# A change to a kernel

A Trainium2 kernel in Tile. Each change is traced through the code before it is run; then its result is given, and at the end why.

## The inputs

From the reference program:

~~~python
D_MODEL = 1024
BATCH = 1
SEQ = 256
DEPTH = 2
N_A_LAYERS = DEPTH // 2
N_B_LAYERS = DEPTH - N_A_LAYERS
MLSTM_HEADS = 4
MLSTM_INNER = 2 * D_MODEL
MLSTM_HEAD_DIM = MLSTM_INNER // MLSTM_HEADS
CONV_WIDTH = 4
MLSTM_CHUNK = 128
ATTN_HEADS = 16
ATTN_HEAD_DIM = D_MODEL // ATTN_HEADS
MOBA_BLOCK = 256
MOBA_TOPK = 3
MOBA_QCHUNK = 32
N_EXPERTS = 16
N_GROUPS = 4
EXPERTS_PER_GROUP = N_EXPERTS // N_GROUPS
MOE_TOPK = 2
D_FF_EXPERT = 512
MOE_ROW_BLOCK = 256
DEEPNORM_ALPHA = (2.0 * DEPTH) ** 0.25
DEEPNORM_BETA = (8.0 * DEPTH) ** -0.25
LN_EPS = 1e-5
N_MOD_PER_LAYER = 6
kernel_name = 'hybrid_mlstm_moba_groupmoe'
~~~

The reference program's inputs, by name, type and shape:

~~~text
x: float32 [1, 256, 1024]
c: float32 [1, 1024]
w_ada: float32 [1024, 14336]
b_ada: float32 [14336]
ln_g: float32 [2, 2, 1024]
ln_b: float32 [2, 2, 1024]
a_w_in: float32 [1, 1024, 4096]
a_conv_w: float32 [1, 4, 2048]
a_conv_b: float32 [1, 2048]
a_wq: float32 [1, 4, 512, 512]
a_wk: float32 [1, 4, 512, 512]
a_wv: float32 [1, 4, 512, 512]
a_w_if: float32 [1, 2048, 8]
a_b_if: float32 [1, 8]
a_gn_g: float32 [1, 2048]
a_skip: float32 [1, 2048]
a_w_out: float32 [1, 2048, 1024]
b_w_kv: float32 [1024, 2048]
b_wq: float32 [1, 1024, 1024]
b_wo: float32 [1, 1024, 1024]
moe_w_router: float32 [1024, 16]
moe_b_router: float32 [16]
moe_w_gate: float32 [2, 16, 1024, 512]
moe_w_up: float32 [2, 16, 1024, 512]
moe_w_down: float32 [2, 16, 512, 1024]
~~~

## The kernel

This version passes the check below. Parts that the changes do not touch are left out, as marked.

~~~python
from collections import deque
from contextlib import ExitStack
import numpy as np
import concourse.bass as bass
import concourse.tile as tile
from concourse import mybir
F32 = mybir.dt.float32
F32R = mybir.dt.float32r
BF16 = mybir.dt.bfloat16
I32 = mybir.dt.int32
AF = mybir.ActivationFunctionType
OP = mybir.AluOpType
AX = mybir.AxisListType
PSUM = bass.MemoryType.PSUM
P = 128
D = 1024
S = 256
NT = S // P
KD = D // P
DI = 2048
KI = DI // P
NH = 4
DH = DI // NH
AH = 16
E = 16
NG = 4
SLOTS = 64
ALPHA = (2.0 * 2) ** 0.25
EPS = 1e-5
RING = 10
RING2 = 11
EXTRA = 4
RATE = (0.9, 1.3, 0.9)
ON_PE = (2, 4, 12, 6)
WA = 3
WB = 3
AHEAD = 100
FIRST = 300
QZ = 3
LO_TAGS = ("yh", "yl", "aT", "shared")
SMALL = 1
LATE = 2
WARM = 5, 4
PIN = True
S0 = 1
GROUPS = 3
START = dict(p=(1, "P"), P=(0, "P"), v=(1, "V"), V=(0, "V"))
LOW = (), (2,), (2,), (2,)
SEQ = "dddvVd1xsd0dss", "dddvVd1xsd0dss", "dddvVd1xsd0dss"
FILL = 8, 4, 14
LEAD = 1, 4
PE_ORDER = 1, 0, 4, 3, 2
LAST = (0, 256), (256, 256), (512, 256), (768, 256)
PAST = 4
AT = 2, 6
BACC = dict(dynamic_dma_scratch_size=1024)
BIG = 1e30
def _columns(groups):
    at, span, o = {}, [], 0
    for g, names in enumerate(groups):
        o0 = o
        for n, w in names:
            at[n] = (g, o - o0, w)
            o += w
        span.append((o0, o - o0))
    return at, span, o
PC, PC_SPAN, NPC = _columns(((("c", KD), ("bada", 112), ("lng", 32), ("lnb", 32), ("wr", KD * E), ("br", E)),
                             (("cb", KI), ("gn", KI), ("skip", KI), ("cw", 4 * KI), ("wif", KI * 8), ("bif", 2))))
CS, CS_SPAN, NCS = _columns(((("ident", P), ("sel4", 1), ("iota", SLOTS), ("selr", E)),
                             (("hide", S), ("before", P), ("self", 12)), (("dist", 384),)))
def constants():
    a = np.zeros((P, NCS), np.float32)
    p = np.arange(P)[:, None]
    f = np.arange(P)[None, :]
    def put(name, v):
        g, o, w = CS[name]
        o += CS_SPAN[g][0]
        a[:, o:o + w] = v
    put("ident", np.eye(P))
    tri = np.where(p <= f, 0.0, BIG)
    put("hide", np.concatenate([tri, np.zeros((P, P))], 1))
    dd = (p - f).astype(np.float64)
    put("dist", np.concatenate([np.where(dd >= 0, dd, BIG), dd + P, np.where(dd >= 0, dd, BIG)], 1))
    put("before", (p < f))
    put("iota", np.arange(SLOTS)[None, :])
    put("sel4", p % 32 == 0)
    m = np.zeros((P, 12))
    for g in range(4):
        for j in range(4):
            m[32 * g + j, j] = 1
            m[32 * g + 4 + j, 4 + j] = 1
    put("self", m)
    m = np.zeros((P, E))
    for g in range(4):
        for j in range(E):
            m[32 * g + j, j] = 1
    put("selr", m)
    return a
class Ordered:
    pinned = False
    def __init__(self, tc, engine):
        self.tc, self.engine = tc, engine
    def __getattr__(self, name):
        f = getattr(self.engine, name)
        if not Ordered.pinned:
            return f
        def g(*a, **kw):
            return self.tc.keep_in_program_order(f(*a, **kw))
        return g
class Blocks:
    def __init__(self, parts):
        self.parts = parts
    def __getitem__(self, key):
        p, k, n = key
        size = self.parts[0].shape[1]
        i, j = (k, k + 1) if isinstance(k, int) else (k.start, k.stop)
        assert (j - 1) // size == i // size
        return self.parts[i // size][p, i % size if isinstance(k, int) else slice(i % size, (j - 1) % size + 1), n]
def body(tc, **aps):
    with ExitStack() as ctx:
        _body(ctx, tc, **aps)
def _body(ctx, tc, x, w_ada, a_w_in, a_wq, a_wk, a_wv, a_w_out, b_w_kv, b_wq, b_wo, moe_w_gate, moe_w_up,
          moe_w_down, pc, rows, cst, out):
    nc = tc.nc
    V, A, T = [Ordered(tc, e) for e in (nc.vector, nc.scalar, nc.tensor)]
    G = nc.gpsimd
    keep = ctx.enter_context(tc.tile_pool(name="keep", bufs=1))
    small = ctx.enter_context(tc.tile_pool(name="small", bufs=2))
    ring = ctx.enter_context(tc.tile_pool(name="ring", bufs=RING * 2))
    psA = ctx.enter_context(tc.tile_pool(name="psA", bufs=4, space=PSUM))
    psB = ctx.enter_context(tc.tile_pool(name="psB", bufs=4, space=PSUM))
    def bankA(name):
        return psA.tile([P, 512], F32, tag="A", name=name)
    def bankB(name):
        return psB.tile([P, 512], F32, tag="B", name=name)
    cs = {0: keep.tile([P, CS_SPAN[0][1]], F32, name="cs")}
    pk = {0: keep.tile([P, PC_SPAN[0][1]], F32, name="pk")}
    xt = keep.tile([P, NT, D], F32, name="xt")
    rw = keep.tile([P, P], F32, name="rw")
    G.memset(rw, 0.0)
    nc.sync.dma_start(pk[0][:, 0:KD], pc[:, 0:KD])
    def load_x(q):
        nc.sync.dma_start(xt[:, :, 256 * q:256 * q + 256], x[:, 256 * q:256 * q + 256].rearrange("(t p) d -> p t d", p=P))
    def C(name):
        g, o, w = CS[name]
        return cs[g][:, o:o + w]
    def K(name):
        g, o, w = PC[name]
        return pk[g][:, o:o + w]
    def load_group(pool, tiles, spans, src, g, queue=A):
        o, w = spans[g]
        tiles[g] = pool.tile([P, w], F32, name=f"group{len(tiles)}_{w}")
        queue.dma_start(tiles[g], src[:, o:o + w])
    ident = C("ident")
    more, plan = deque(), deque()
    work = []
    count = [0]
    def pieces(name, *srcs):
        count[0] += 1
        srcs = [src.rearrange("(k p) n -> p k n", p=P) for src in srcs]
        _, k, n = srcs[0].shape
        m = min(1024 // n, k)
        parts = [[] for _ in srcs]
        for i in range(k // m):
            for z, src in enumerate(srcs):
                pool = ring
                if plan and plan[0]:
                    pool = more[0]
                    more.rotate(-1)
                plan.rotate(-1)
                parts[z].append(pool.tile([P, m, n], F32, tag="w", name=f"{name}_{z}{i}"))
                nc.sync.dma_start(parts[z][i], src[:, m * i:m * i + m, :])
        return [Blocks(v) for v in parts]
    def piece(name, src):
        return pieces(name, src)[0]
    def more_rings(stack, n, name, side=None, lead=0):
        new = [stack.enter_context(tc.tile_pool(name=f"{name}{i}", bufs=1, side=side, reuse_waits="tile")) for i in range(n)]
        more.extendleft(new if side is None else new[::-1])
        make_plan(lead)
        def end():
            for p in new:
                more.remove(p)
            make_plan(0)
        stack.callback(end)
    def make_plan(lead):
        plan.clear()
        if more:
            n, m = 2 * RING + len(more) - lead, len(more)
            plan.extend([0] * lead + [(i + 1) * m // n - i * m // n for i in range(n)])
    def room(name, n):
        return [ring.tile([P, 1024], F32, tag="w", name=f"{name}{i}") for i in range(n)]
    def cols(w, j, name):
        v = [piece(f"{name}_{i}", w[512 * i:512 * i + 512, 512 * j:512 * j + 512]) for i in range(2)]
        return lambda k: v[k // 4][:, k % 4:k % 4 + 2, :]
    def split(pool, src, name, dst=None, low=None):
        if dst is None:
            dst = pool.tile([P, 2, 2, 512], F32R, tag="whl", name=name)
        with tc.high_priority(AHEAD):
            A.copy(dst[:, 0], src)
            (low or V).tensor_tensor(dst[:, 1], src, dst[:, 0].bitcast(F32), op=OP.subtract)
        return [(dst[:, 0, i, :], dst[:, 1, i, :]) for i in range(2)]
    def split_to(hi, lo, src):
        A.copy(hi, src)
        V.tensor_tensor(lo, src, hi.bitcast(F32), op=OP.subtract)
    def mm3(ps, l, r, start, stop):
        T.matmul(ps, l[0], r[0], start=start, stop=False, skip_group_check=True)
        T.matmul(ps, l[0], r[1], start=False, stop=False, skip_group_check=True)
        T.matmul(ps, l[1], r[0], start=False, stop=stop, skip_group_check=True)
    def block_cm(banks, w, act, start, stop):
        for c in range(4):
            o = banks[c // 2][:, 256 * (c % 2):256 * (c % 2) + 256]
            mm3(o, tuple(v[:, P * c:P * c + P] for v in w), act, start and c % 2 == 0, stop)
    def dense_cm(pool, w, ks, act, banks, name, part=None):
        for i in range(0, len(ks), 2):
            if part is not None and i not in part:
                continue
            pump()
            ws = split(pool, w(ks[i]), f"{name}{ks[i]}")
            for z in range(2):
                if z:
                    pump()
                block_cm(banks, ws[z], act(i + z), i + z == 0, i + z == len(ks) - 1)
    def dense_tm(pool, w, ks, act, banks, name):
        for i in range(0, len(ks), 2):
            pump()
            ws = split(pool, w(ks[i]), f"{name}{ks[i]}")
            for z in range(2):
                if z:
                    pump()
                for t in range(NT):
                    mm3(banks[t], act(i + z, t), ws[z], i + z == 0, i + z == len(ks) - 1)
    mod = keep.tile([P, 14, KD], F32, name="mod")
    coef = keep.tile([P, 8, KD], F32, name="coef")
    csil = K("c")
    epsc = keep.tile([P, 1], F32, name="epsc")
    warm = keep.tile([P, 1], F32, name="warm")
    wr = keep.tile([P, KD * E + E], F32, name="wr")
    rb = keep.tile([P, 2 * E], F32, name="rb")
    G.memset(wr, 0.0)
    ones = keep.tile([P, 1], F32, name="ones")
# ... lines 241 to 244 left out
    gaterow = {}
    before = keep.tile([P, P], BF16, name="before")
    onesq = keep.tile([P, 1], BF16, name="onesq")
    G.memset(onesq, 1.0)
    def stay_warm(n, name):
        if n:
            ps = bankB(f"warm{name}")
        for _ in range(n):
            tc.keep_in_program_order(T.matmul(ps, onesq.to_broadcast([P, P]), onesq.to_broadcast([P, 512]), start=True, stop=True))
    def shared(name):
        return keep.tile([P, 512], F32, tag="shared", name=name)
    def is_gate(j):
        return j < 12 and j % 3 == 2
    def ada_load(j, hf, i):
        return piece(f"ada{j}_{hf}_{i}", w_ada[512 * i:512 * i + 512, D * j + 512 * hf:D * j + 512 * hf + 512])
    def ada_sum(j, hf, red, accs):
# ... lines 261 to 269 left out
        if not is_gate(j):
            mr = small.tile([P, 256], F32, tag="cv", name=f"mr{j}_{hf}")
# ... lines 272 to 281 left out
    def ada_columns(j, hf, mr):
        pt = bankB(f"adat{j}_{hf}")
        q = slice(64 * hf, 64 * hf + 64)
        for b in range(2):
            T.transpose(pt[:, 64 * b:64 * b + 64], mr[q, P * b:P * b + P], ident[q, q])
        k = 4 * hf
        V.tensor_tensor(mod[:, j, k:k + 4].rearrange("p (g b) -> p b g", b=2),
                        pt[:, 0:P].rearrange("p (b g z) -> p b g z", b=2, g=2)[:, :, :, 0],
                        K("bada")[:, 8 * j + k:8 * j + k + 4].rearrange("p (g b) -> p b g", b=2), op=OP.add)
    def ada_end(j, hf, red, accs, delay):
        mr = ada_sum(j, hf, red, accs)
        for _ in range(delay):
            yield 0
        if not is_gate(j):
            ada_columns(j, hf, mr)
    def ada_steps(j, hf, nacc=1, delay=8):
        acc = [work[0].tile([P, 512], F32, tag="adacc", name=f"adacc{j}_{hf}_{i}") for i in range(nacc)]
# ... lines 299 to 309 left out
        for _ in range(delay):
            yield 0
        yield from ada_end(j, hf, ones.to_broadcast([P, 32]), acc, delay // 4)
    def ada_pe(j, hf, delay=2):
        ps = bankB(f"adapp{j}_{hf}")
        for i in range(2):
            w = ada_load(j, hf, i)
            for k in range(4):
                T.matmul(ps[32 * k:32 * k + 32, :], csil[:, 4 * i + k:4 * i + k + 1].to_broadcast([P, 32]), w[:, k, :],
                         start=(i == 0), stop=(i == 1))
        pr = work[0].tile([P, 512], F32, tag="adacc", name=f"adapr{j}_{hf}")
        A.copy(pr, ps)
        yield 8
        for _ in range(delay):
            yield 0
        yield from ada_end(j, hf, C("sel4").to_broadcast([P, 32]), [pr], delay)
    def run_all(g):
        for _ in g:
            pass
# ... lines 329 to 331 left out
    def step(g):
        try:
            return next(g)
        except StopIteration:
            return None
    def pump():
        for p in list(tail):
            if step(p[1]) is None:
                tail.remove(p)
        rate[1] = min(rate[1] + rate[0], 4.0)
        while todo and rate[1] >= 1:
            r = step(todo[0][1])
            if r:
                rate[1] -= r
            else:
                tail.append(todo.popleft())
    def ada_all(js=range(14)):
        for q in (tail, todo):
            for p in [p for p in q if p[0] in js]:
                run_all(p[1])
                q.remove(p)
    def queue(js, r):
        rate[0] = r
        todo.extend((j, (ada_pe if j in ON_PE else ada_steps)(j, hf)) for j in js for hf in range(2))
    def gate_rows(j):
        gt = keep.tile([P, D], F32, tag="gate", name=f"gate{j}")
        for h in range(2):
            pg = bankB(f"adag{j}_{h}")
            for g in range(2):
                q = 2 * h + g
                T.matmul(pg[:, 256 * g:256 * g + 256], ident[:, 32 * q:32 * q + 1].to_broadcast([P, P]), gaterow[j],
                         start=True, stop=True)
            A.activation(gt[:, 512 * h:512 * h + 512], pg, AF.Identity, bias=ones)
        return gt
    def coefs(i, ln, jsh, ks=slice(0, KD)):
        sc = coef[:, 2 * i, :]
        sh = coef[:, 2 * i + 1, :]
        V.tensor_scalar(sc[:, ks], mod[:, jsh + 1, ks], 1.0, None, op0=OP.add)
        if ln is None:
            V.tensor_copy(sh[:, ks], mod[:, jsh, ks])
        else:
            V.tensor_tensor(sh, sc, K("lnb")[:, 8 * ln:8 * ln + 8], op=OP.mult)
            V.tensor_tensor(sh, sh, mod[:, jsh, :], op=OP.add)
            V.tensor_tensor(sc, sc, K("lng")[:, 8 * ln:8 * ln + 8], op=OP.mult)
        return sc, sh
    def before_moe(layer):
# ... lines 378 to 382 left out
        t = small.tile([P, 2, KD, E], F32, tag="cv", name=f"wrt{layer}")
        for z, m in enumerate((sc, sh)):
            V.tensor_tensor(t[:, z], wk, m.unsqueeze(2).to_broadcast([P, KD, E]), op=OP.mult)
        ps = bankB(f"rb{layer}")
        T.matmul(ps[:, 0:2 * KD * E], ones.to_broadcast([P, P]), t.rearrange("p z k e -> p (z k e)"), start=True, stop=True)
        V.tensor_reduce(rb.rearrange("p (z e) -> p z e", z=2), ps[:, 0:2 * KD * E].rearrange("p (z k e) -> p z e k", z=2, k=KD),
                        axis=AX.X, op=OP.add)
        V.scalar_tensor_tensor(wr[:, 0:KD * E].rearrange("p (k e) -> p k e", e=E), rb[:, 0:E].unsqueeze(1).to_broadcast([P, KD, E]),
                               -1.0 / D, t[:, 0], op0=OP.mult, op1=OP.add)
        return gate
    def ln_rows(ln, t, scale):
        for q in range(2):
            for h in range(2):
                A.activation(t[q][:, 512 * h:512 * h + 512], ln_bank(ln, q, h, bankB), AF.Copy, scale=scale)
        return t
    def ln_bank(ln, q, h, bank):
        pg = bank(f"lnps{ln}_{q}_{h}")
        for z in range(4):
            r = 32 * q + 8 * ln + 4 * h + z
            T.matmul(pg[:, P * z:P * z + P], ident[:, r:r + 1].to_broadcast([P, P]), rw, start=True, stop=True)
        return pg
    def transposed(src, name, k2):
        pt = bankB(f"{name}{k2}")
        for kk in range(2):
            k = 2 * k2 + kk
            for t in range(NT):
                T.transpose(pt[:, 256 * kk + P * t:256 * kk + P * t + P], src[:, t, P * k:P * k + P], ident)
        return pt
    def modulated(src, emit, name):
        for k2 in range(KD // 2):
            pt = transposed(src, name, k2)
            for kk in range(2):
                emit(2 * k2 + kk, pt[:, 256 * kk:256 * kk + 256], k2 % 2)
    def affine(dst, ps, sc, sh, k, odd):
        if odd:
            V.tensor_scalar(dst, ps, sc[:, k:k + 1], sh[:, k:k + 1], op0=OP.mult, op1=OP.add)
        else:
            A.activation(dst, ps, AF.Identity, bias=sh[:, k:k + 1], scale=sc[:, k:k + 1])
    def affine_split(hi, lo, sc, sh, nm):
        def emit(k, ps, odd):
            t = small.tile([P, S], F32, tag="cv", name=f"{nm}{k}")
            affine(t, ps, sc, sh, k, odd)
            split_to(hi[:, k, :], lo[:, k, :], t)
        return emit
    def preload(func):
        ins = A.activation(warm, epsc, func)
        tc.keep_in_program_order(ins)
        return ins.ins
    def rstd_of(dst, var):
        A.activation(dst, var, AF.Sqrt, bias=epsc)
        V.reciprocal(dst, dst)
    def add_gated(t, o, n, y, gate, name, dst=xt):
        c = slice(o, o + n)
        tmp = small.tile([P, 512], F32, tag="lntmp", name=f"lntmp{name}{t}{o}")[:, 0:n]
        V.tensor_tensor(tmp, y, gate[:, c], op=OP.mult)
        V.tensor_tensor(dst[:, t, c], dst[:, t, c], tmp, op=OP.add)
    def ln_stats(src, t, name):
        st = small.tile([P, 4, 6], F32, tag="lnst", name=f"lnst{name}{t}")
        mv = small.tile([P, 2], F32, tag="lnmv", name=f"lnmv{name}{t}")
        rs = small.tile([P, 1], F32, tag="lnrs", name=f"lnrs{name}{t}")
        for i in range(4):
            V.bn_stats(st[:, i, :], src[:, t, 256 * i:256 * i + 256])
        V.bn_aggr(mv, st)
        rstd_of(rs, mv[:, 1:2])
        return mv[:, 0:1], rs
    def normalise(src, t, st, on_act=False):
        if on_act:
            nb = small.tile([P, 1], F32, tag="lnnb", name=f"lnnb{count[0]}_{t}")
            V.scalar_tensor_tensor(nb, st[0], -1.0, st[1], op0=OP.mult, op1=OP.mult)
            return A.activation(xt[:, t, :], src[:, t, :], AF.Identity, bias=nb, scale=st[1])
        return V.tensor_scalar(xt[:, t, :], src[:, t, :], st[0], st[1], op0=OP.subtract, op1=OP.mult)
    def ln_affine(row):
        for t in range(NT):
            G.tensor_tensor(xt[:, t, :], xt[:, t, :], row[0], op=OP.mult)
            G.tensor_tensor(xt[:, t, :], xt[:, t, :], row[1], op=OP.add)
    actx = ExitStack()
    wsp = actx.enter_context(tc.tile_pool(name="wsp", bufs=WA))
    work.append(actx.enter_context(tc.tile_pool(name="worka", bufs=2)))
    pa = actx.enter_context(tc.tile_pool(name="pa", bufs=1))
    pe = actx.enter_context(tc.tile_pool(name="pe", bufs=1))
    ph = pe.tile([P, KD, S], F32R, tag="hh", name="hh")
    xc, vall = {}, {}
    for n in PE_ORDER:
        if n == 4:
            pl_ = pe.tile([P, KD, S], F32R, name="hl")
        else:
            xc[n] = pe.tile([P, 4, S], F32, tag=f"xc{n}", name=f"xc{n}")
            vall[n] = pe.tile([P, NT, DH], F32, tag=f"v{n}", name=f"v{n}")
    ptx = ExitStack()
    pt1 = ptx.enter_context(tc.tile_pool(name="pt", bufs=1, side="right"))
    sT = pe.tile([P, NH, 384], F32, name="sT")
    wif = pe.tile([P, KI, 32], F32, name="wif")
    G.memset(wif, 0.0)
# ... lines 476 to 480 left out
    def start_ada_load(q):
        for m in (1, 0):
            wada[m, q] = piece(f"ada{m}_{q}", w_ada[:, D * m + 256 * q:D * m + 256 * q + 256])
            if m and q == 0:
                nc.sync.dma_start(cs[0][:, 0:P + 1], cst[:, 0:P + 1])
                load_x(0)
                nc.sync.dma_start(pk[0][:, KD:], pc[:, KD:PC_SPAN[0][1]])
            elif m:
                load_x(q)
    def start_sum(q, m, eng):
        w = wada[m, q]
        if eng == "P":
            ps = bankB(f"adas{m}_{q}")
            acc = [work[0].tile([P, 256], F32, tag="adacc", name=f"adacs{m}_{q}")]
            for k in range(KD):
                g = 32 * (k % 4)
                T.matmul(ps[g:g + 32, 0:256], csil[:, k:k + 1].to_broadcast([P, 32]), w[:, k, :],
                         start=(k < 4), stop=(k >= 4), skip_group_check=True)
                if q == 0 and k % 4 == 3:
                    stay_warm(FILL[1], f"{m}{k}")
            with tc.high_priority(FIRST):
                A.copy(acc[0], ps[:, 0:256])
        else:
            two = work[0].tile([P, 2, 256], F32, tag="adacc", name=f"adacs{m}_{q}")
            acc = [two[:, 0], two[:, 1]]
            with tc.high_priority(FIRST):
                for k in range(KD):
# ... lines 508 to 510 left out
                    else:
                        V.scalar_tensor_tensor(a, w[:, k, :], c, a, op0=OP.mult, op1=OP.add)
        sums[m, q] = acc, C("sel4") if eng == "P" else ones
    def start_mod(q, m):
        acc, red = sums[m, q]
        pt = bankB(f"adat{m}_{q}")
        with tc.high_priority(FIRST):
            for b in range(2):
                for i, a in enumerate(acc):
                    T.matmul(pt[:, b:b + 1], a[:, P * b:P * b + P], red, start=(i == 0), stop=(i == len(acc) - 1))
            k = slice(2 * q, 2 * q + 2)
            if m:
                V.scalar_tensor_tensor(sc[:, k], pt[:, 0:2], 1.0, K("bada")[:, KD + 2 * q:KD + 2 * q + 2], op0=OP.add, op1=OP.add)
            else:
                V.tensor_tensor(sh[:, k], pt[:, 0:2], K("bada")[:, k], op=OP.add)
    def start_x(q):
        x_ = small.tile([P, 2, S], F32, tag="lntmp", name=f"xT0_{q}")
        A.copy(x_, transposed(xt, "tx", q).rearrange("p (k s) -> p k s", k=2))
        return x_
    def start_emit(q, x_):
        with tc.high_priority(FIRST):
            t = [small.tile([P, S], F32, tag="cv", name=f"aff0_{q}_{kk}") for kk in range(2)]
            for kk in range(2):
                k = 2 * q + kk
                affine(ph[:, k, :], x_[:, kk, :], sc, sh, k, 0)
                affine(t[kk], x_[:, kk, :], sc, sh, k, 1)
            for kk in range(2):
                k = 2 * q + kk
                V.tensor_tensor(pl_[:, k, :], t[kk], ph[:, k, :].bitcast(F32), op=OP.subtract)
    def start_split(q):
        h = sum(z == q for z, _ in halves)
        halves[q, h] = split(wsp, win[h, 2 * q], f"win{h}_{2 * q}", low=G if h in LOW[q] else None)
    def start_loads(q):
        for h in range(3):
            win[h, 2 * q] = piece(f"win{h}_{q}", a_w_in[256 * q:256 * q + 256, 512 * h:512 * h + 512])[:, 0:2, :]
        if q == GROUPS:
            load_group(pa, pk, PC_SPAN, pc, 1, nc.sync)
            G.tensor_copy(wif[:, :, 0:8], K("wif").rearrange("p (k j) -> p k j", j=8))
            nc.sync.dma_start(cs[0][:, P + 1:], cst[:, P + 1:CS_SPAN[0][1]])
            load_group(pa, cs, CS_SPAN, cst, 1, nc.sync)
            nc.sync.dma_start(rw[0:96, :], rows)
            G.tensor_copy(before, C("before"))
    def start_dense(q, hs=range(3)):
        for h in hs:
            ws = halves[q, h] if (q, h) in halves else split(wsp, win[h, 2 * q], f"win{h}_{2 * q}")
            for z in range(2):
                k = 2 * q + z
                block_cm(banks[h], ws[z], hact(k), k == 0, k == KD - 1)
                yield
# ... lines 560 to 572 left out
    for _ in range(3 - S0):
# ... lines 574 to 592 left out
        for _ in dense:
# ... lines 594 to 597 left out
    def xm_part(h, banks=None):
# ... lines 599 to 601 left out
        xm = pt1.tile([P, 4, 3 + S], F32, tag="xm", name=f"xm{h}")
# ... lines 603 to 605 left out
        mh = pt1.tile([P, 4, S], F32R, tag="mh", name=f"mh{h}")
        ml = pt1.tile([P, 4, S], F32R, tag="ml", name=f"ml{h}")
        split_to(mh, ml, xm[:, :, 3:3 + S])
        cw = K("cw").rearrange("p (j k) -> p j k", j=4)
        cv = pa.tile([P, 4, S], F32, tag="q", name=f"cv{h}")
        for j in range(4):
            for c in range(4):
                n = 4 * h + c
                if j == 0:
                    A.activation(cv[:, c, :], xm[:, c, 0:S], AF.Identity, bias=K("cb")[:, n:n + 1], scale=cw[:, 0, n:n + 1])
                else:
                    V.scalar_tensor_tensor(cv[:, c, :], xm[:, c, j:j + S], cw[:, j, n:n + 1], cv[:, c, :], op0=OP.mult, op1=OP.add)
        A.activation(xc[h], cv, AF.Silu)
        ch = pa.tile([P, 4, S], F32R, tag="ch", name=f"ch{h}")
        cl = pt1.tile([P, 4, S], F32R, tag="cl", name=f"cl{h}")
        split_to(ch, cl, xc[h])
        return mh, ml, ch, cl
    def qkv_part(h, parts):
        mh, ml, ch, cl = parts
        wv, wq, wk = [(lambda v: lambda k: v[:, k:k + 2, :])(piece(f"w{n}{h}", w[h])) for n, w in (("v", a_wv), ("q", a_wq), ("k", a_wk))]
        banks = [bankA(f"v{h}_{t}") for t in range(NT)]
# ... lines 627 to 629 left out
        qT = pa.tile([P, 4, S], F32, tag="q", name=f"qT{h}")
        kT = pa.tile([P, 4, S], F32, tag="k", name=f"kT{h}")
# ... lines 632 to 643 left out
    def gates_part():
        pif = bankB("pif")
        for i in range(4):
            for g in range(4):
                T.matmul(pif[32 * g:32 * g + 32, 0:S], wif[:, 4 * i + g, :], xc[i][:, g, :], start=(i == 0), stop=(i == 3))
        sif = pa.tile([P, S], F32, name="sif")
        V.tensor_copy(sif, pif[:, 0:S])
        pg2 = bankB("pgates")
        T.matmul(pg2[0:NH, 0:S], C("self")[:, 0:4], sif, start=True, stop=True)
        T.matmul(pg2[0:NH, S:2 * S], C("self")[:, 4:8], sif, start=True, stop=True)
        r1 = [small.tile([NH, 2, S], F32, tag="lntmp", name=f"grow{i}") for i in range(2)]
        gi, gf, ge, gu = [r1[i // 2][:, i % 2, :] for i in range(4)]
        gl, gd = [small.tile([NH, S], F32, tag="cv", name=f"growa{i}") for i in range(2)]
        gb, gz = gd, sif[0:NH, :]
        gg, gm = ge, gu
        V.tensor_scalar(gi, pg2[0:NH, 0:S], K("bif")[0:NH, 0:1], None, op0=OP.add)
        V.tensor_scalar(gf, pg2[0:NH, S:2 * S], K("bif")[0:NH, 1:2], None, op0=OP.add)
        V.scalar_tensor_tensor(ge, gf, -1.0, gf, op0=OP.mult, op1=OP.min)
        A.activation(ge, ge, AF.Exp)
        V.tensor_scalar(gu, ge, 1.0, None, op0=OP.add)
        A.activation(gl, gu, AF.Ln)
        V.tensor_scalar(gd, gu, -1.0, None, op0=OP.add)
        V.tensor_tensor(gd, ge, gd, op=OP.subtract)
        V.reciprocal(gu, gu)
        V.tensor_tensor(gd, gd, gu, op=OP.mult)
        V.tensor_tensor(gl, gl, gd, op=OP.add)
        V.scalar_tensor_tensor(gf, gf, 0.0, gl, op0=OP.min, op1=OP.subtract)
        G.memset(gz, 0.0)
        V.tensor_tensor_scan(gb, gf, gz, 0.0, op0=OP.add, op1=OP.add)
        V.tensor_tensor(gg, gi, gb, op=OP.subtract)
        gM = pa.tile([P, S], F32, name="gM")
        G.memset(gM, 0.0)
        V.tensor_tensor_scan(gM[0:NH, :], gg, gz, 0.0, op0=OP.max, op1=OP.max)
        V.tensor_tensor(gm, gb, gM[0:NH, :], op=OP.add)
        A.activation(gm, gm, AF.Exp, scale=-1.0)
        pcol = bankB("pgcol")
        for t in range(NT):
            T.transpose(pcol[:, 8 * t:8 * t + 4], gg[:, P * t:P * t + P], ident[0:NH, 0:NH])
            T.transpose(pcol[:, 8 * t + 4:8 * t + 8], gm[:, P * t:P * t + P], ident[0:NH, 0:NH])
        gcol = pa.tile([P, NT, 8], F32, name="gcol")
        V.tensor_copy(gcol, pcol[:, 0:16].rearrange("p (t j) -> p t j", t=2))
        return gM, gcol
    def decay_part(h, gM, gcol):
        hide = C("hide")
        pm = bankB(f"pm{h}")
        T.matmul(pm[:, 0:S], ident[:, h:h + 1].to_broadcast([P, P]), gM, start=True, stop=True)
        arg = small.tile([P, 384], F32, tag="lntmp", name=f"arg{h}")
        V.scalar_tensor_tensor(arg[:, 0:S], pm[:, 0:S], gcol[:, 0, h:h + 1], hide, op0=OP.subtract, op1=OP.max)
        V.scalar_tensor_tensor(arg[:, S:384], pm[:, P:S], gcol[:, 1, h:h + 1], hide[:, 0:P], op0=OP.subtract, op1=OP.max)
        A.activation(arg, arg, AF.Exp, scale=-1.0)
        V.tensor_tensor(sT[:, h, :], sT[:, h, :], arg, op=OP.mult)
    for _ in start_dense(3, range(1)):
        pass
    parts = xm_part(0, banks[0])
    for _ in start_dense(3, range(1, 3)):
# ... lines 699 to 703 left out
        parts = nxt
# ... lines 705 to 709 left out
    def z_dense(h, part):
        if h not in zs:
            zs[h] = cols(a_w_in, 4 + h, f"wz{h}"), [(bankA if h < 2 else bankB)(f"z{h}_{i}") for i in range(2)]
        dense_cm(wsp, zs[h][0], range(KD), hact, zs[h][1], f"wz{h}_", part)
    def z_out(h):
        sz = pa.tile([P, 4, S], F32, tag=("q", "k")[h % 2], name=f"sz{h}")
        for i in range(2):
            A.activation(sz[:, 2 * i:2 * i + 2, :], zs[h][1][i].rearrange("p (a b) -> p a b", a=2), AF.Silu)
        return sz
    def z_part(h):
        z_dense(h, range(KD))
        return z_out(h)
# ... lines 722 to 729 left out
    dr = small.tile([P, S], F32, tag="cv", name="denrow")
# ... lines 731 to 734 left out
    den = pa.tile([P, NT, NH], F32, name="den")
    pdv = pdt[:, 0:S].rearrange("p (t h z) -> p t h z", t=NT, h=NH)[:, :, :, 0]
    V.scalar_tensor_tensor(den, pdv, -1.0, gcol[:, :, 4:8], op0=OP.mult, op1=OP.max)
    V.tensor_tensor(den, den, pdv, op=OP.max)
    V.reciprocal(den, den)
    den2 = pa.tile([P, NT, NH], F32, name="den2")
    V.tensor_tensor(den2, den, den, op=OP.mult)
    def num_part(h):
# ... lines 743 to 749 left out
        mv = small.tile([P, NT, 2], F32, tag="gnmv", name=f"gnmv{h}")
        for t in range(NT):
            st = small.tile([P, 6], F32, tag="gnst", name=f"gnst{h}_{t}")
            V.bn_stats(st, nums[t])
            V.bn_aggr(mv[:, t, :], st)
        sg = small.tile([P, NT], F32, tag="sg", name=f"sg{h}")
# ... lines 756 to 758 left out
        hn = pa.tile([P, NT, DH], F32, tag="ch", name=f"hn{h}")
        nb = small.tile([P, NT], F32, tag="gnnb", name=f"gnnb{h}")
# ... lines 761 to 764 left out
    def act_part(h, hn):
        hl = []
        def room_for():
            for n in ("v", "xc"):
                hl.append(pe.tile([P, 4, S], F32R, tag=f"{n}{h % 2}", name=f"a{n}{h}"))
        def split_half(c2):
            c = slice(2 * c2, 2 * c2 + 2)
            split_to(hl[0][:, c, :], hl[1][:, c, :], sz[h][:, c, :])
        if h >= 2:
            room_for()
        for c2 in range(2):
# ... lines 776 to 780 left out
            for c in range(2):
                n = 4 * h + 2 * c2 + c
                u = small.tile([P, S], F32, tag="cv", name=f"u{n}")
                A.activation(u, pt[:, 256 * c:256 * c + 256], AF.Copy, scale=K("gn")[:, n:n + 1])
                V.scalar_tensor_tensor(u, xc[h][:, n % 4, :], K("skip")[:, n:n + 1], u, op0=OP.mult, op1=OP.add)
# ... lines 786 to 794 left out
    def wout_load(h):
        return [piece(f"wout{h}_{hf}", a_w_out[512 * h:512 * h + 512, 512 * hf:512 * hf + 512]) for hf in range(2)]
    def wout_part(h, w, ahl):
        ws = {}
        late = pe.tile([P, 2, 2, 512], F32R, tag="hh", name="wlate") if h == 3 else None
# ... lines 800 to 829 left out
    def moe(layer, y, gate1, last):
        ln0 = 2 * layer
        jm = 6 * layer + 3
        with ExitStack() as mc:
            pm = mc.enter_context(tc.tile_pool(name=f"pm{layer}", bufs=1, reuse_waits="tile"))
            p2 = mc.enter_context(tc.tile_pool(name=f"pmd{layer}", bufs=2, reuse_waits="tile"))
            more_rings(mc, 2 * RING2 - len(more), f"ring2{layer}_", lead=LEAD[layer])
            sc, sh = coef[:, 2, :], coef[:, 3, :]
            pl = bankB(f"pl{layer}")
            xT = pm.tile([P, NT, KD, P], F32, tag="xe", name=f"xT{layer}")
            xh = pm.tile([P, NT, D], F32R, tag="acc", name=f"xh{layer}")
            xl = {(t, h): (keep if n == "shared" else pm).tile([P, 512], F32R, tag=n, name=f"xl{layer}_{t}{h}")
                  for (t, h), n in zip(((0, 0), (0, 1), (1, 0), (1, 1)), LO_TAGS)}
            lg = pm.tile([P, NT, E], F32, name=f"lg{layer}")
            for t in range(NT):
                for h in range(2):
                    add_gated(t, 512 * h, 512, y[t][h], gate1, f"m{layer}")
                for h in range(2):
                    pt = bankB(f"th{layer}_{t}{h}")
                    for k in range(4):
                        T.transpose(pt[:, P * k:P * k + P], xt[:, t, 512 * h + P * k:512 * h + P * k + P], ident)
                    A.copy(xT[:, t, 4 * h:4 * h + 4, :], pt.rearrange("p (k s) -> p k s", k=4))
                pr = bankB(f"pr{layer}_{t}")
# ... lines 853 to 855 left out
                lr = small.tile([P, P], F32, tag="cv", name=f"lr{layer}_{t}")
                V.tensor_copy(lr, pr[:, 0:P])
                T.matmul(pl[:, E * t:E * t + E], lr, C("selr"), start=True, stop=True)
                st = ln_stats(xt, t, f"m{layer}")
                V.scalar_tensor_tensor(lg[:, t, :], pl[:, E * t:E * t + E], st[1], rb[:, E:], op0=OP.mult, op1=OP.add)
# ... lines 861 to 863 left out
            def split_x(t):
                with tc.issue_after(end):
                    A.copy(xh[:, t, :], xt[:, t, :])
                for h in range(2):
                    c = slice(512 * h, 512 * h + 512)
                    G.tensor_tensor(xl[t, h], xt[:, t, c], xh[:, t, c].bitcast(F32), op=OP.subtract)
            split_x(0)
            def sm(nm, shape, dt=F32):
                return pm.tile([P] + shape, dt, name=f"{nm}_{layer}")
            def bc(t, n):
                return t.unsqueeze(len(t.shape)).to_broadcast(list(t.shape) + [n])
            pe = sm("pexp", [NT, E])
            s1 = sm("s1", [NT])
            s2 = sm("s2", [NT])
# ... lines 878 to 887 left out
            def losses(dst, s):
                for d, ge, lt in ((1, 0, 1), (2, 2, 2), (3, 1, 0)):
                    V.tensor_tensor(dst[:, :, d:4, ge], s[:, :, 0:4 - d], s[:, :, d:4], op=OP.is_ge)
                    V.tensor_tensor(dst[:, :, 0:4 - d, lt], s[:, :, 0:4 - d], s[:, :, d:4], op=OP.is_lt)
# ... lines 892 to 919 left out
            W = sm("W", [NT, E])
# ... lines 921 to 926 left out
            def onehot(q):
                oh = ohs[q] = pm.tile([P, NT, 4, SLOTS], F32R, tag="oh", name=f"onehot{layer}_{q}")
                for t in range(NT):
                    V.tensor_tensor(oh[:, t], bc(pos[:, t, 4 * q:4 * q + 4], SLOTS),
                                    C("iota").unsqueeze(1).to_broadcast([P, 4, SLOTS]), op=OP.is_equal)
# ... lines 932 to 940 left out
            def slots(t, e, n):
                return ohs[e // 4][:, t, e % 4:e % 4 + n, :].rearrange("p e s -> p (e s)")
            def gather(q):
                xe = pm.tile([P, KD, 256], F32, tag="xe", name=f"xe{layer}_{q}")
                for k2 in range(KD // 2):
                    if q:
                        hi = pm.tile([P, NT, S], F32R, tag=("yh", "aT")[k2 % 2], name=f"ghi{layer}_{q}{k2}")
                        lo = (small if k2 % 2 else pm).tile([P, NT, S], F32R, tag=("yl", "lntmp")[k2 % 2], name=f"glo{layer}_{q}{k2}")
# ... lines 949 to 966 left out
            def slots_T(b):
                pt = bankB(f"oT{layer}_{b}")
                for t in range(NT):
                    T.transpose(pt[:, P * t:P * t + P], slots(t, 2 * b, 2).bitcast(F32), ident)
                for t in range(NT):
                    T.matmul(pt[:, 256:256 + E], slots(t, 2 * b, 2).bitcast(F32), W[:, t, :], start=(t == 0), stop=(t == NT - 1))
                ohT[b] = p2.tile([P, S], F32R, tag="ohT", name=f"ohT{layer}_{b}")
                V.tensor_copy(ohT[b], pt[:, 0:S])
                for z in range(2):
                    V.tensor_copy(wsl[64 * z:64 * z + 64, b:b + 1], pt[64 * z:64 * z + 64, 256 + 2 * b + z:257 + 2 * b + z])
            def chunks(b):
                return ((0, 512), (512, 512)) if b < E // 2 - SMALL else LAST
# ... lines 979 to 985 left out
            def load(b, part, ahead=0):
                n = max(i for i, (c, p, _) in enumerate(order) if (c, p) == (b, part)) + 1 + ahead
                for c, p, i in order[len(ws):n]:
                    if p < 2:
                        src = [(moe_w_gate, moe_w_up)[p][layer, 2 * c + z, 512 * i:512 * i + 512, :] for z in range(2)]
                    else:
                        o, w = chunks(c)[i]
                        src = [moe_w_down[layer, 2 * c + z, :, o:o + w] for z in range(2)]
                    ws[c, p, i] = pieces(f"w{layer}_{c}_{p}{i}", *src)
            def gate_up(b, xe, p, name, between=None, bank=bankA):
                ps = bank(f"{name}{layer}_{b}")
                for k in range(KD):
                    if between and k == KD // 2:
                        between()
                    for z in range(2):
                        T.matmul(ps[64 * z:64 * z + 64, :], xe[:, k, P * (b % 2) + 64 * z:P * (b % 2) + 64 * z + 64],
                                 ws[b, p, k // 4][z][:, k % 4, :], start=(k == 0), stop=(k == KD - 1))
                return ps
            def gated(b, pg):
                a = shared(f"a{layer}_{b}")
                A.activation(a, pg, AF.Silu)
                return a
            def up_part(b, xe, a):
                pu = gate_up(b, xe, 1, "pu")
                V.tensor_tensor(a, a, pu, op=OP.mult)
            def transposed_a(b, a, tag="aT"):
                pt = bankB(f"aT{layer}_{b}")
                for k in range(4):
                    T.transpose(pt[:, P * k:P * k + P], a[:, P * k:P * k + P], ident)
                aT = pm.tile([P, 4, P], F32, tag=tag, name=f"aT{layer}_{b}")
                A.copy(aT, pt.rearrange("p (k s) -> p k s", k=4))
                return aT
            def down(b, h, py, aT):
                for k in range(4):
                    for z in range(2):
                        T.matmul(py[64 * z:64 * z + 64, :], aT[:, k, 64 * z:64 * z + 64], ws[b, 2, h][z][:, k, :],
                                 start=(k == 0), stop=(k == 3))
            def combine(b, h, y):
                o, w = chunks(b)[h]
                for t in range(NT):
                    po = bankB(f"po{layer}_{b}_{t}{h}")[:, 0:w]
                    oh = ohT[b][:, P * t:P * t + P]
                    if b == last_b:
                        T.matmul(po, oh.bitcast(F32), y, start=True, stop=True)
                        V.tensor_tensor(acc[:, t, o:o + w], acc[:, t, o:o + w], po, op=OP.add)
                    else:
                        for i in range(2):
                            T.matmul(po, oh, y[i], start=i == 0, stop=i == 1)
                        add_gated(t, o, w, po, gate, f"e{layer}_{b}_", acc)
            def outputs(b, h, py):
                o, w = chunks(b)[h]
                if b == last_b:
                    if not yg:
                        yg.append(pm.tile([P, D], F32, tag="xe", name=f"yg{layer}"))
                    y = yg[0][:, o:o + w]
                    V.scalar_tensor_tensor(y, py, wsl[:, b:b + 1], gate[:, o:o + w], op0=OP.mult, op1=OP.mult)
                    return y
                yh, yl = [pm.tile([P, w], F32R, tag=n, name=f"{n}{layer}_{b}_{h}") for n in ("yh", "yl")]
                A.activation(yh, py, AF.Copy, scale=wsl[:, b:b + 1])
                V.scalar_tensor_tensor(yl, py, wsl[:, b:b + 1], yh.bitcast(F32), op0=OP.mult, op1=OP.subtract)
                return yh, yl
            yg = []
            def down_part(*pairs):
                held = None
                for b, aT in pairs:
                    for h, (o, w) in enumerate(chunks(b)):
                        py = bankA(f"py{layer}_{b}_{h}")[:, 0:w]
                        down(b, h, py, aT)
                        if held:
                            combine(*held)
                        held = b, h, outputs(b, h, py)
                combine(*held)
            def overflow():
                with tc.tile_pool(name=f"ov{layer}", bufs=1) as po_:
# ... lines 1060 to 1063 left out
                    def next_w():
                        turn[0] += 1
                        return wts[turn[0] % 4]
# ... lines 1067 to 1073 left out
                    cnt = po_.tile([P, 1], F32, name=f"ocnt{layer}")
                    V.memset(cnt, 0.0)
                    with tc.For_i(0, E, 1) as e:
                        sel = po_.tile([P, E], F32, name=f"osel{layer}")
                        wc = po_.tile([P, NT], F32, name=f"owc{layer}")
                        V.tensor_scalar(sel, C("iota")[:, 0:E], cnt, None, op0=OP.is_equal)
                        V.tensor_scalar(cnt, cnt, 1.0, None, op0=OP.add)
                        for t in range(NT):
                            s2 = po_.tile([P, E], F32, name=f"os2{layer}_{t}")
                            V.tensor_tensor(s2, W2[:, t, :], sel, op=OP.mult)
                            V.tensor_reduce(wc[:, t:t + 1], s2, axis=AX.X, op=OP.add)
                        for t in range(NT):
# ... lines 1086 to 1100 left out
                            for h in range(2):
# ... lines 1102 to 1108 left out
                                tmp = small.tile([P, 512], F32, tag="lntmp", name=f"oy{layer}_{t}{h}")
# ... lines 1110 to 1116 left out
            acc = pm.tile([P, NT, D], F32, tag="acc", name=f"acc{layer}")
# ... lines 1118 to 1123 left out
            def rest():
                n = nc.values_load(mxi[0:1, 0:1], min_val=0, max_val=S)
                with tc.If(n > SLOTS):
                    overflow()
# ... lines 1128 to 1165 left out
    wsp = bctx.enter_context(tc.tile_pool(name="wspb", bufs=WB, reuse_waits="tile"))
    pbh = bctx.enter_context(tc.tile_pool(name="pbh", bufs=1, reuse_waits="tile"))
    pb3 = bctx.enter_context(tc.tile_pool(name="pb3", bufs=3, reuse_waits="tile"))
    work[0] = bctx.enter_context(tc.tile_pool(name="workb", bufs=2, reuse_waits="tile"))
    pb = bctx.enter_context(tc.tile_pool(name="pb", bufs=1, reuse_waits="tile"))
    ptq = ctx.enter_context(ExitStack())
    pq = ptq.enter_context(tc.tile_pool(name="pq", bufs=1, side="right"))
    qh = pq.tile([P, KD, S], F32R, name="qh")
    ql = pq.tile([P, KD, S], F32R, name="ql")
    kh = pb.tile([P, KD, S], F32R, name="kh")
    kl = pb.tile([P, KD, S], F32R, name="kl")
# ... lines 1177 to 1179 left out
    kT = pbh.tile([P, KD, S], F32, tag="kT", name="bkT")
    vv = pbh.tile([P, NT, D], F32, tag="vv", name="bv")
    qs = [pb.tile([P, 2, S], F32, name=f"qs{i}") for i in range(QZ)]
    load_group(pb, cs, CS_SPAN, cst, 2)
    dist = C("dist")
    def k_part(i):
        w = cols(b_w_kv, i, f"wk_{i}")
        banks = [bankA(f"bk{i}_{c}") for c in range(2)]
        dense_cm(wsp, w, range(KD), lambda k: (kh[:, k, :], kl[:, k, :]), banks, f"bk{i}_")
        for c in range(2):
            A.copy(kT[:, 4 * i + 2 * c:4 * i + 2 * c + 2, :], banks[c].rearrange("p (a b) -> p a b", a=2))
    def v_part(i):
        w = cols(b_w_kv, 2 + i, f"wv_{i}")
        banks = [bankA(f"bv{i}_{t}") for t in range(NT)]
        dense_tm(wsp, w, range(KD), lambda k, t: (kh[:, k, P * t:P * t + P], kl[:, k, P * t:P * t + P]), banks, f"bv{i}_")
        for t in range(NT):
            A.copy(vv[:, t, 512 * i:512 * i + 512], banks[t])
    def q_part(i):
        w = cols(b_wq, i, f"wq_{i}")
        banks = [bankA(f"bq{i}_{c}") for c in range(2)]
        dense_cm(wsp, w, range(KD), lambda k: (qh[:, k, :], ql[:, k, :]), banks, f"bq{i}_")
        for c2 in range(2):
            V.tensor_scalar(qs[(2 * i + c2) % QZ], banks[c2].rearrange("p (a b) -> p a b", a=2), 0.125, None, op0=OP.mult)
    def scores(e):
        q = qs[(e // 2) % QZ]
        sb = pb3.tile([P, 2, 384], F32, tag="sb", name=f"sb{e}")
# ... lines 1206 to 1213 left out
        mx = small.tile([P, NT, 2], F32, tag="mx", name=f"mx{e}")
        sm_ = small.tile([P, NT, 2], F32, tag="smx", name=f"smx{e}")
        parts = [(t, par, slice(P * t, P + S * t)) for t in range(NT) for par in range(2)]
# ... lines 1217 to 1224 left out
    def attend(e, sb, bank=bankA):
        po = bank(f"bo{e}")
        pT = []
        for par in range(2):
# ... lines 1229 to 1232 left out
            pT.append(work[0].tile([P, 384], F32, tag="pT", name=f"bpT{h}"))
# ... lines 1234 to 1245 left out
    lnrow = pbh.tile([P, 2, D], F32, tag="oh", name="lnrow")
    ln_affine(ln_rows(1, [lnrow[:, q, :] for q in range(2)], ALPHA))
    oh_ = pbh.tile([P, KD, S], F32R, tag="oh", name="oh_")
    ol_ = pbh.tile([P, KD, S], F32R, name="ol_")
# ... lines 1250 to 1275 left out
    def wo_mm(t, hf, k, wp):
        mm3(yB[t][hf], (oh_[:, k, P * t:P * t + P], ol_[:, k, P * t:P * t + P]), wp, k == 0, k == KD - 1)
# ... lines 1278 to 1288 left out
    late = [pbh.tile([P, 2, 2, 512], F32R, tag=n, name=f"{n}_wo") for n in ("kT", "vv")]
# ... lines 1290 to 1302 left out
_BIG = ['x', 'w_ada', 'a_w_in', 'a_wq', 'a_wk', 'a_wv', 'a_w_out', 'b_w_kv', 'b_wq', 'b_wo', 'moe_w_gate', 'moe_w_up',
        'moe_w_down']
_OUT = (S, D)
# ... lines 1306 to 1315 left out
    parts = dict(c=ch(i["c"]), bada=ch(i["b_ada"][None]), lng=ch(i["ln_g"].reshape(4, D)), lnb=ch(i["ln_b"].reshape(4, D)),
                 cb=ch(i["a_conv_b"]), gn=ch(i["a_gn_g"]), skip=ch(i["a_skip"]), cw=ch(i["a_conv_w"][0]),
                 wif=ck(i["a_w_if"][0]), wr=ck(i["moe_w_router"]), bif=b, br=np.broadcast_to(i["moe_b_router"][None], (P, E)))
# ... lines 1319 to 1322 left out
def kernel(**inputs):
# ... lines 1324 to 1328 left out
    for n, a in arr.items():
        feeds[f"in_{n}_dram"] = a
        args[n] = nc.dram_tensor(f"in_{n}_dram", a.shape, mybir.dt.from_np(a.dtype), kind="ExternalInput").ap()
    args["out"] = nc.dram_tensor("out_0_dram", _OUT, F32, kind="ExternalOutput").ap()
# ... lines 1333 to 1337 left out
~~~

## The check

Each version is built for the chip and then run in the instruction-level simulator with its race detector on. The run must end, and the outputs must be finite and agree with the reference within bounds. A version can fail by a data race, a semaphore race, a deadlock, NaN or inf, wrong values, a read of memory that it has not written, or a refusal by the build. The simulator fills memory that was never written with NaN and refuses most reads of bytes that still belong to an earlier tile. Tile gives a tile its slot at its first write; tiles of one tag take their slots in the order in which the code first writes them, while other ready work may be reordered; a deadlock over slots is found when the kernel is built.

## Change 1, to the kernel above

~~~diff
--- before.py
+++ after.py
@@ -28,7 +28,7 @@
 ALPHA = (2.0 * 2) ** 0.25
 EPS = 1e-5
 RING = 10
-RING2 = 11
+RING2 = 21
 EXTRA = 4
 RATE = (0.9, 1.3, 0.9)
 ON_PE = (2, 4, 12, 6)
@@ -65,8 +65,8 @@
         span.append((o0, o - o0))
     return at, span, o
 PC, PC_SPAN, NPC = _columns(((("c", KD), ("bada", 112), ("lng", 32), ("lnb", 32), ("wr", KD * E), ("br", E)),
-                             (("cb", KI), ("gn", KI), ("skip", KI), ("cw", 4 * KI), ("wif", KI * 8), ("bif", 2))))
-CS, CS_SPAN, NCS = _columns(((("ident", P), ("sel4", 1), ("iota", SLOTS), ("selr", E)),
+                             (("wif", KI * 8), ("cb", KI), ("gn", KI), ("skip", KI), ("cw", 4 * KI), ("bif", 2))))
+CS, CS_SPAN, NCS = _columns(((("ident", P), ("sel4", 1), ("iota", SLOTS), ("selr", E), ("pick", 20), ("low", 1)),
                              (("hide", S), ("before", P), ("self", 12)), (("dist", 384),)))
 def constants():
     a = np.zeros((P, NCS), np.float32)
@@ -84,6 +84,13 @@
     put("before", (p < f))
     put("iota", np.arange(SLOTS)[None, :])
     put("sel4", p % 32 == 0)
+    m = np.zeros((P, 20))
+    for r in range(16):
+        m[r, r] = m[64 + r, r] = 1
+    for q in range(4):
+        m[32 * q, 16 + q] = m[32 * q + 16, 16 + q] = 1
+    put("pick", m)
+    put("low", -((p % 32) // 16))
     m = np.zeros((P, 12))
     for g in range(4):
         for j in range(4):
@@ -138,6 +145,8 @@
     xt = keep.tile([P, NT, D], F32, name="xt")
     rw = keep.tile([P, P], F32, name="rw")
     G.memset(rw, 0.0)
+    lnr = keep.tile([P, 512], F32R, name="lnr")
+    pick = keep.tile([P, 20], F32R, name="pick")
     nc.sync.dma_start(pk[0][:, 0:KD], pc[:, 0:KD])
     def load_x(q):
         nc.sync.dma_start(xt[:, :, 256 * q:256 * q + 256], x[:, 256 * q:256 * q + 256].rearrange("(t p) d -> p t d", p=P))
@@ -355,12 +364,15 @@
         todo.extend((j, (ada_pe if j in ON_PE else ada_steps)(j, hf)) for j in js for hf in range(2))
     def gate_rows(j):
         gt = keep.tile([P, D], F32, tag="gate", name=f"gate{j}")
+        hi = small.tile([P, 256], F32R, tag="cv", name=f"gh{j}")
+        hl = small.tile([P, 256], F32R, tag="cv", name=f"gl{j}")
+        V.tensor_copy(hi, gaterow[j])
+        V.scalar_tensor_tensor(hl, hi.bitcast(F32), C("low"), gaterow[j], op0=OP.mult, op1=OP.add)
         for h in range(2):
             pg = bankB(f"adag{j}_{h}")
             for g in range(2):
                 q = 2 * h + g
-                T.matmul(pg[:, 256 * g:256 * g + 256], ident[:, 32 * q:32 * q + 1].to_broadcast([P, P]), gaterow[j],
-                         start=True, stop=True)
+                T.matmul(pg[:, 256 * g:256 * g + 256], pick[:, 16 + q:17 + q].to_broadcast([P, P]), hl, start=True, stop=True)
             A.activation(gt[:, 512 * h:512 * h + 512], pg, AF.Identity, bias=ones)
         return gt
     def coefs(i, ln, jsh, ks=slice(0, KD)):
@@ -397,9 +409,8 @@
         return t
     def ln_bank(ln, q, h, bank):
         pg = bank(f"lnps{ln}_{q}_{h}")
-        for z in range(4):
-            r = 32 * q + 8 * ln + 4 * h + z
-            T.matmul(pg[:, P * z:P * z + P], ident[:, r:r + 1].to_broadcast([P, P]), rw, start=True, stop=True)
+        r = 8 * q + 2 * ln + h
+        T.matmul(pg, pick[:, r:r + 1].to_broadcast([P, P]), lnr, start=True, stop=True)
         return pg
     def transposed(src, name, k2):
         pt = bankB(f"{name}{k2}")
@@ -471,8 +482,6 @@
     ptx = ExitStack()
     pt1 = ptx.enter_context(tc.tile_pool(name="pt", bufs=1, side="right"))
     sT = pe.tile([P, NH, 384], F32, name="sT")
-    wif = pe.tile([P, KI, 32], F32, name="wif")
-    G.memset(wif, 0.0)
     win = {}
     banks = [[(bankA, bankB)[h // 2](f"xm{h}_{i}") for i in range(2)] for h in range(3)]
     hact = lambda k: (ph[:, k, :], pl_[:, k, :])
@@ -545,10 +554,15 @@
             win[h, 2 * q] = piece(f"win{h}_{q}", a_w_in[256 * q:256 * q + 256, 512 * h:512 * h + 512])[:, 0:2, :]
         if q == GROUPS:
             load_group(pa, pk, PC_SPAN, pc, 1, nc.sync)
-            G.tensor_copy(wif[:, :, 0:8], K("wif").rearrange("p (k j) -> p k j", j=8))
             nc.sync.dma_start(cs[0][:, P + 1:], cst[:, P + 1:CS_SPAN[0][1]])
             load_group(pa, cs, CS_SPAN, cst, 1, nc.sync)
-            nc.sync.dma_start(rw[0:96, :], rows)
+            nc.sync.dma_start(rw[64:96, :], rows[64:96, :])
+            lnf = room("lnf", 1)[0][:, 0:512]
+            G.memset(lnf, 0.0)
+            for o in (0, 64):
+                nc.sync.dma_start(lnf[o:o + 16, :], rows[0:64, :].rearrange("(r z) n -> r (z n)", z=4))
+            G.tensor_copy(lnr, lnf)
+            G.tensor_copy(pick, C("pick"))
             G.tensor_copy(before, C("before"))
     def start_dense(q, hs=range(3)):
         for h in hs:
@@ -645,7 +659,7 @@
         pif = bankB("pif")
         for i in range(4):
             for g in range(4):
-                T.matmul(pif[32 * g:32 * g + 32, 0:S], wif[:, 4 * i + g, :], xc[i][:, g, :], start=(i == 0), stop=(i == 3))
+                T.matmul(pif[32 * g:32 * g + 32, 0:S], pk[1][:, 32 * i + 8 * g:32 * i + 8 * g + 32], xc[i][:, g, :], start=(i == 0), stop=(i == 3))
         sif = pa.tile([P, S], F32, name="sif")
         V.tensor_copy(sif, pif[:, 0:S])
         pg2 = bankB("pgates")
@@ -833,7 +847,7 @@
         with ExitStack() as mc:
             pm = mc.enter_context(tc.tile_pool(name=f"pm{layer}", bufs=1, reuse_waits="tile"))
             p2 = mc.enter_context(tc.tile_pool(name=f"pmd{layer}", bufs=2, reuse_waits="tile"))
-            more_rings(mc, 2 * RING2 - len(more), f"ring2{layer}_", lead=LEAD[layer])
+            more_rings(mc, RING2 - len(more), f"ring2{layer}_", lead=LEAD[layer])
             sc, sh = coef[:, 2, :], coef[:, 3, :]
             pl = bankB(f"pl{layer}")
             xT = pm.tile([P, NT, KD, P], F32, tag="xe", name=f"xT{layer}")
~~~

### Trace

1. The diff, hunk by hunk.
 - `RING2` goes from 11 to 21.
 - `PC` group 1 puts `wif` first. `CS` group 0 gains `pick` (20 columns) and `low` (1 column).
 - `constants()` fills `pick` and `low`.
 - New `keep` tiles: `lnr` [128, 512] F32R and `pick` [128, 20] F32R.
 - `gate_rows` adds two tiles `hi` and `hl` of tag `cv`, and its matmuls become F32R through `pick`.
 - `ln_bank` turns four F32 matmuls on `rw` into one F32R matmul on `lnr`, writing one bank of 512 columns.
 - The padded `wif` tile and its memset go.
 - `start_loads(3)` loads only `rw[64:96]`, fills a ring tile `lnf`, and copies it to `lnr`; `pick` is copied too.
 - `gates_part` reads `pk[1]` in place of `wif`.
 - `more_rings` gets `RING2 - len(more)`.

2. Ring count. Before, the argument was 2 * 11 - len(more) = 22 - len(more); now it is 21 - len(more). That is one slot of 1024 fp32 values, 4 KiB, fewer in the MoE phase. `make_plan` derives `n` and `m` from `len(more)`, so with 21 extra tiles and lead 1, n = 20 + 21 - 1 = 40 and the 40 entries sum to 21. The plan remains consistent with the rings.

3. Column layout. Group 1 of `PC` is now wif 0..127, cb 128..143, gn 144..159, skip 160..175, cw 176..239, bif 240..241, 242 in all. `K(name)` takes its offsets from `PC`, so the printed readers follow. The lines that pack the host array are left out (1319 to 1322) and are not judged.

4. Do the 32-wide windows in `gates_part` stay inside and carry the right weights? The first trip, i=0, g=0, reads columns 0..31. A middle trip, i=1, g=2, reads 48..79. The last, i=3, g=3, reads 120..151, below 242. The block for n = 4i+g begins at 8n = 32i+8g, so the first eight columns are its gate weights. The other 24 used to be zeros and now give finite sums on rows 32g+8..32g+31 of `pif`. `C("self")` has ones only at rows 32g+j and 32g+4+j for j in 0..3, so those sums meet zero weights. The `load_group` DMA writes all of `pk[1]`. The removed memset and copy had no other printed reader. No fault here.

5. `gate_rows`, with `low` = -((p % 32) // 16): 0 for rows 0..15 of each 32 and -1 for rows 16..31. `V.tensor_copy(hi, gaterow[j])` rounds to F32R. Then `hl = hi * low + gaterow`: rows 0..15 hold the rounded value, rows 16..31 hold the remainder. `pick` column 16+q has ones at rows 32q and 32q+16. For q=0, rows 0 and 16 give high plus low; for q=3, rows 96 and 112 do. This needs `gaterow` repeated over each 32 rows. The 32-wide broadcast `red` passed to `ada_sum` points that way, though its storing lines are left out. The operands are SBUF fp32-sized tiles on VectorE, all starting at partition 0, with `C("low")` a [P, 1] scalar. If `gaterow` is so repeated, the arithmetic closes.

6. Could the two `cv` tiles deadlock? The tag has 2 slots, and `hi` and `hl` live together. `mr` in `ada_sum` is also of tag `cv` and may be held over yields until `ada_columns`. A conflict would need such a generator still in `tail` when `gate_rows` runs. `hi` is last read by the `hl` instruction, so it releases early. The calls to `gate_rows` are not printed, so this remains a small doubt.

7. `lnf` and its writers. `room("lnf", 1)` takes one slot of the 20 in the ring. `G.memset(lnf, 0.0)` writes columns 0..511 on all 128 partitions, which are all that are read afterwards. The two DMAs overwrite partitions 0..15 and 64..79. The source `rows[0:64]` with z=4 becomes [16, 512], matching each destination. Tile orders memset, DMA and copy through the tile's history, so neither unwritten bytes nor a race appear. `pick` is copied from `C("pick")` after the DMA of `cs[0][:, P + 1:]`, which covers it.

8. Index agreement in `ln_bank`. The old row was 32q + 8ln + 4h + z; dividing by 4 gives r = 8q + 2ln + h, the new index. First: q=0, ln=0, h=0, r=0. A middle one: q=1, ln=1, h=0, r=10, old rows 40..43. Last: q=1, ln=3, h=1, r=15, old rows 60..63. The output is 512 fp32 columns, one 2 KiB bank, the most that the Trainium skill's PSUM page lets one matmul write. The index map is correct.

9. What does the contraction add up? `m[r, r] = m[64 + r, r] = 1` gives column r two ones, at partitions r and 64 + r. TensorE computes `lhsT.T @ rhs`, as the Trainium skill's TensorE page states. With every stationary column equal to `pick[:, r]`, each output row is `lnr[r, :] + lnr[64 + r, :]`. For that to equal the parameter row, partition r must hold the high part and partition 64 + r the remainder.

10. Does any line put the remainder at 64..79? The loop `for o in (0, 64)` sends the same source to both places. `G.tensor_copy(lnr, lnf)` then rounds all partitions alike, so `lnr[64 + r]` equals `lnr[r]`. `lnr` is a new name, so any line writing it must be an added line of the diff; the only one is that copy. There is no subtraction corresponding to the `hl` step of `gate_rows`. The sum is therefore twice the rounded value: a gain of 1.0 comes out as 2.0.

11. Does the doubling reach the output? `ln_rows` copies the bank with `scale`, and `ln_affine(ln_rows(1, ..., ALPHA))` multiplies `xt` by the gain row and adds the bias row. Both are doubled, so the residual after layer 0 is doubled against what the reference carries. Nothing printed halves it. The values are finite, and a factor of two is far from rounding.

12. Remaining places. `rw[64:96]` is still loaded and `rw[0:64]` is zero from the memset; the old `ln_bank` is the printed reader of those rows. `keep` grows by 2048 + 80 + 84 bytes before padding, the A phase loses the `wif` tile of 16 * 32 * 4 = 2048 bytes, and the MoE phase loses 4 KiB. The full total cannot be formed. The broadcast F32R stationary operand is new in form; the Trainium skill does not say that it is refused.

13. Weighing. The doubled LayerNorm rows arise on every schedule and follow from printed lines alone. The `cv` slot pressure and the space total are only possible troubles, though either would strike earlier, at build. The forecast is a run that ends with finite but wrong values.

Verdict before the run: it gives wrong values (chance of passing: 3 in 100).

### Result

The version deadlocked.

~~~text
DeadlockException: Deadlock detected!
Tile gl2_3144 (needed by I-3146, InstTensorScalarPtr from kernel.py::370) is waiting for a slot of tag 'cv' of pool 'small' (bufs=2); all of that tag's slots are held by gh2_3143, mr7_0_3137.
Tile lnps0_0_0_3396 (needed by I-3397, InstMatmult from kernel.py::413) is waiting for a slot of tag 'A' of pool 'psA' (bufs=4); all of that tag's slots are held by y0_0_2318, y0_1_2319, y1_0_2320, y1_1_2321.
Tile w0_2_00_10_3749 (needed by I-3750, InstDMACopy from kernel.py::181) is waiting for a slot of tag 'w' of pool 'ring' (bufs=20); all of that tag's slots are held by w0_0_00_00_3477, w0_0_00_10_3479, w0_0_00_11_3483, w0_0_01_10_3487, w0_0_01_11_3491, w0_0_10_10_3495, w0_0_10_11_3499, w0_0_11_10_3503, w0_0_11_11_3507, w0_0_20_00_3525, w0_0_20_01_3529, w0_0_21_00_3533, w0_0_21_01_3537, w0_1_00_10_3511, w0_1_00_11_3515, w0_1_01_01_3521, w0_1_10_00_3731, w0_1_10_01_3735, w0_1_11_00_3739, w0_1_11_01_3743.
Tile w0_2_00_11_3753 (needed by I-3754, InstDMACopy from kernel.py::181) is waiting for a slot of tag 'w' of pool 'ring20_16' (bufs=1); all of that tag's slots are held by w0_0_00_01_3481.
Tile w0_2_01_10_3757 (needed by I-3758, InstDMACopy from kernel.py::181) is waiting for a slot of tag 'w' of pool 'ring20_15' (bufs=1); all of that tag's slots are held by w0_0_01_00_3485.
Tile w0_2_01_11_3761 (needed by I-3762, InstDMACopy from kernel.py::181) is waiting for a slot of tag 'w' of pool 'ring20_14' (bufs=1); all of that tag's slots are held by w0_0_01_01_3489.
Tile w0_1_20_10_3765 (needed by I-3766, InstDMACopy from kernel.py::181) is waiting for a slot of tag 'w' of pool 'ring20_13' (bufs=1); all of that tag's slots are held by w0_0_10_00_3493.
Tile w0_1_20_11_3769 (needed by I-3770, InstDMACopy from kernel.py::181) is waiting for a slot of tag 'w' of pool 'ring20_12' (bufs=1); all of that tag's slots are held by w0_0_10_01_3497.
[cut]
~~~

## Trying a fix

The message's first line: `gl2` waits for tag `cv` (bufs=2), held by `gh2` and `mr7_0`. `gate_rows(2)` writes `hi`, then needs a second slot for `hl`; `hi` is freed only by the instruction that writes `hl`. Step 6 named this danger but missed that dependence. `mr7_0` likely waits for `ada_columns` later on. The change's line `hl = small.tile` therefore asks for a third slot. The `y`, ring and `lnps0_0_0` lines look like followers; the message is cut. One repair is to need one slot only: overwriting the rounded tile in place costs no space, unlike a new tag. Steps 9 to 11 already found the doubled `lnr`, which this hid; partitions 64 to 79 must become the remainder.

~~~diff
--- before.py
+++ after.py
@@ -365,8 +365,7 @@
     def gate_rows(j):
         gt = keep.tile([P, D], F32, tag="gate", name=f"gate{j}")
-        hi = small.tile([P, 256], F32R, tag="cv", name=f"gh{j}")
         hl = small.tile([P, 256], F32R, tag="cv", name=f"gl{j}")
-        V.tensor_copy(hi, gaterow[j])
-        V.scalar_tensor_tensor(hl, hi.bitcast(F32), C("low"), gaterow[j], op0=OP.mult, op1=OP.add)
+        V.tensor_copy(hl, gaterow[j])
+        V.scalar_tensor_tensor(hl, hl.bitcast(F32), C("low"), gaterow[j], op0=OP.mult, op1=OP.add)
         for h in range(2):
             pg = bankB(f"adag{j}_{h}")
@@ -562,5 +561,7 @@
             for o in (0, 64):
                 nc.sync.dma_start(lnf[o:o + 16, :], rows[0:64, :].rearrange("(r z) n -> r (z n)", z=4))
-            G.tensor_copy(lnr, lnf)
+            G.tensor_copy(lnr[0:64, :], lnf[0:64, :])
+            G.tensor_copy(lnr[64:128, :], lnf[64:128, :])
+            G.tensor_tensor(lnr[64:128, :], lnf[64:128, :], lnr[64:128, :].bitcast(F32), op=OP.subtract)
             G.tensor_copy(pick, C("pick"))
             G.tensor_copy(before, C("before"))
~~~

With `mr7_0` held, one `cv` slot is left, and `hl` now needs exactly one; its matmuls free it. The subtraction puts the remainder at 64 to 79, so `ln_bank` adds high and low parts. Copy and subtraction both start at partition 64, so each Q7 core keeps its own partitions. No space is added. Two `mr` tiles held at another gate, or a space total not yet reached, could still fail it; neither seems likely. Chance of passing: 77 in 100.

The patched version passed the check.

The patched version passed, so one `cv` slot is enough for `gate_rows`, and the outputs agree with the reference; it was not run on a chip. The patch cures both faults and keeps all that the change set out to do. That `mr7_0` waits for `ada_columns` was a guess at left-out calls. No run tested either hunk alone.

## Why change 1 failed

By the check's rule, tiles of one tag get their slots in code order, and a tile keeps its slot until its readers finish. `mr7_0` is freed by the transposes of `ada_columns`, which by the message must be emitted after `gate_rows(2)`. They cannot come first: they write a `bankB` tile, and the earlier bank of that tag, `adag2_0`, is first written by a matmul that reads `hl`. The message does not print that edge; it follows from the rule.

Before the change `gate_rows` took no `cv` slot: its matmuls read `gaterow[j]` directly, so a held `mr` tile could not stop it.

The second fault falls under another rule: a sum of two parts restores a value only if the second part is the remainder of the first. Each matmul of the old `ln_bank` selected a single row of `rw`, so nothing was counted twice.

On a chip. The build stops while the instructions are being ordered, so no program exists and nothing reaches a chip.

The trace in hindsight. Step 6 went wrong. It named the conflict, then wrote "`hi` is last read by the `hl` instruction, so it releases early". That instruction is the one that needs the second slot. The step then called the rest "a small doubt". The printed `for _ in range(delay): yield 0` between `ada_sum` and `ada_columns` shows that an `mr` tile can outlive other emitted code. With two slots, one live `mr` already leaves too few. Whether one is live at the `gate_rows` call is not in the printed code; the message settles it.

Step 13 ranked the doubled rows first while noting that slot trouble would strike at build; build faults come before values.

Steps 9 to 11 found a second fault: `lnr[64 + r]` equals `lnr[r]`. The patched version removes it with the added subtraction, and its pass agrees with the finding; the wrong values themselves were never run.

To carry over. When a change adds tiles to a tag, count the new tiles that must be live at once together with every tile of that tag that other code may still hold there, such as a generator across its yields. The sum must not exceed the slots unless a held tile can be released without the new ones; a tile read by the instruction that waits for the slot does not count as released.
